# A change to a kernel

A Trainium2 kernel in Tile. Each change is traced through the code before it is run; then its result is given, and at the end why.

## The inputs

From the reference program:

~~~python
D_MODEL = 2048
BATCH = 1
SEQ = 256
DEPTH = 2
GRID_W = 64
CTX_LEN = 256
HD = 64
H_A = 8
D_A = H_A * HD
H_B = 12
HKV_B = 4
D_B = H_B * HD
KV_B = HKV_B * HD
H_C = 6
NOPE_C = 128
ROPE_DIM = 64
QK_C = NOPE_C + ROPE_DIM
V_C = 128
D_C = H_C * V_C
Q_LORA = 768
KV_LORA = 512
D_MIX = D_A + D_B + D_C
N_IN = 3 * D_A + D_B + 2 * KV_B + Q_LORA + KV_LORA + ROPE_DIM + D_MIX
NA_ROWS = 8
NA_COLS = 16
SW_WINDOW = 128
SW_BLOCK = 128
Q_BLOCK = 128
ROPE_BASE = 10000.0
ADA_SCALE = 0.5
EPS = 1e-6
NEG_INF = -1e30
DEPTH_2 = 1
MEM_LEN = 256
SG_CHUNK = 128
SG_GROUPS = 8
SG_WIDTH = D_MODEL // 2
SG_GROUP_DIM = SG_WIDTH // SG_GROUPS
GLA_HEADS = 4
GLA_DK = D_MODEL // 2
GLA_DV = D_MODEL
GLA_HEAD_K = GLA_DK // GLA_HEADS
GLA_HEAD_V = GLA_DV // GLA_HEADS
GLA_GATE_RANK = 16
GLA_TAU = 16.0
GLA_CHUNK = 64
GLA_LOG_DECAY_MIN = -1.0
XA_HEADS = 4
XA_HEAD_DIM = 128
XA_WIDTH = XA_HEADS * XA_HEAD_DIM
D_FF = 5632
CONV_WIDTH = 3
_drawn_inputs = setup_inputs
def setup_inputs(seed=0):
    out = dict(first_inputs(seed))
    for name, value in second_inputs(seed + 1).items():
        if name != "x":
            out[name + "_2"] = value
    return out
def setup_inputs(seed=0):
    import zlib
    import numpy as np
    out = dict(_drawn_inputs(seed))
    spreads = {}
    factors = {'norm_w': 8.0,
     'b_ada': 8.0,
     'qn_a': 8.0,
     'kn_a': 8.0,
     'rpb_a': 8.0,
     'qn_b': 8.0,
     'kn_b': 8.0,
     'sink_b': 8.0,
     'qa_norm': 8.0,
     'kva_norm': 8.0,
     'w_qb': 2.855,
     'qn_c': 8.0,
     'kn_c': 8.0,
     'sg_ln_b_2': 64.0,
     'ffn_conv_b_2': 31.608,
     'pre_norm_mix_2': 7.51,
     'sg_ln_g_2': 8.0,
     'sg_b_2': 8.0,
     'gla_w_gate2_2': 8.0,
     'gla_b_gate_2': 24.45,
     'gla_norm_g_2': 8.0,
     'post_norm_mix_2': 8.0,
     'pre_norm_xa_2': 8.0,
     'mem_norm_g_2': 8.0,
     'post_norm_xa_2': 8.0,
     'pre_norm_ffn_2': 8.0,
     'post_norm_ffn_2': 8.0}
    for name, (base, spread) in spreads.items():
        noise = np.random.default_rng([zlib.crc32(name.encode()), seed]).standard_normal(out[name].shape)
        drawn = base * np.exp(spread * noise) if base else spread * noise
        out[name] = __import__('jax').numpy.asarray(drawn.astype(out[name].dtype))
    for name, factor in factors.items():
        out[name] = (out[name] * factor).astype(out[name].dtype)
    return out
~~~

## The kernel

This version passes the check below. Parts that the changes do not touch are left out, as marked.

~~~python
import math
from contextlib import ExitStack
import numpy as np
import concourse.bass as bass
import concourse.tile as tile
from concourse import mybir
from concourse._compat import with_exitstack
from concourse.masks import make_identity
F32 = mybir.dt.float32
F32R = mybir.dt.float32r
AF = mybir.ActivationFunctionType
OP = mybir.AluOpType
AX = mybir.AxisListType
UNITS = 51
HOLD = 3
# ... lines 16 to 26 left out
for _l in range(2):
    _vt(f"norm{_l}", 16)
# ... lines 29 to 50 left out
def constants():
# ... lines 52 to 57 left out
    qc, kc = 63 - p % 64, np.arange(64)
    st = np.clip(qc - 8, 0, 48)
    put("amask", np.where((kc[None] >= st[:, None]) & (kc[None] < st[:, None] + 16), 0.0, NEG))
# ... lines 61 to 70 left out
    same = p[:, None] // 64 == p[None] // 64
    put("tri", same & (p[:, None] <= p[None]))
    put("stri", same & (p[:, None] > p[None]))
    return out
class Act:
    def __init__(self, T, n, make):
        self.T, self.n, self.make, self.per, self.units = T, n, make, 512 // T, []
        self.limit, self.ahead = -(-n // self.per), 1
    def need(self, u):
        while len(self.units) < min(u + 1, self.limit):
            self.units.append(self.make(len(self.units)))
    def part(self, kt, which):
        u = kt // self.per
        self.need(u + self.ahead)
        o = kt % self.per * self.T
        return self.units[u][which][:, o:o + self.T]
    def tok(self, kt, col):
        return tuple(self.part(kt, w)[:, col * 128:col * 128 + 128] for w in (0, 1))
class Pair:
    def __init__(self, a, b):
        self.a, self.b = a, b
    def tok(self, kt, col):
        return self.a.tok(kt, col) if col < 2 else self.b.tok(kt, col - 2)
# ... lines 94 to 106 stand in the diff
        self.up = ctx.enter_context(tc.tile_pool(name="units", bufs=1))
        self.sm = ctx.enter_context(tc.tile_pool(name="small", bufs=8))
        self.ps = ctx.enter_context(tc.tile_pool(name="psum", bufs=1, space=bass.MemoryType.PSUM))
        self.nu = self.alt = 0
        self.vt = self.const.tile([128, NVT], F32, name="vt")
        nc.scalar.dma_start(self.vt, a["vt"])
        self.cs = self.const.tile([128, NCS], F32, name="cs")
        nc.scalar.dma_start(self.cs, a["cst"])
        self.ident = self.const.tile([128, 128], F32, name="ident")
        make_identity(nc, self.ident)
        self.ones = self.const.tile([128, 128], F32, name="ones")
        nc.vector.memset(self.ones, 1.0)
        self.mhalf = self.const.tile([128, 16], F32, name="mhalf")
        nc.vector.memset(self.mhalf, -0.5)
    def v(self, name, i=0, n=1):
        a = VT[name][0] + i
        return self.vt[:, a:a + n]
    def c(self, name):
        a, n = CS[name]
        return self.cs[:, a:a + n]
    def name(self, n):
        self.nu += 1
        return f"{n}_{self.nu}"
    def U(self, name, dt=F32):
        return self.up.tile([128, 512], dt, name=self.name(name), tag="U", bufs=UNITS)
    def temp(self, name, tag="t2", bufs=3):
        return self.str.tile([128, 512], F32, name=self.name(name), tag=tag, bufs=bufs)
    def B(self, name, tag=None, bufs=2, cols=512, dt=F32):
        return self.bp.tile([128, cols], dt, name=self.name(name), tag=tag or name, bufs=bufs)
    def psum(self, tag, name="p"):
        return self.ps.tile([128, 512], F32, name=self.name(f"{name}{tag}"), tag=tag,
                            bufs={"d": 4, "s": 2, "t": 1, "o": 1}[tag])
# ... lines 139 to 156 stand in the diff
        self.side_credit += self.side_rate
        while self.side_credit >= 1:
            self.side_credit -= 1
# ... lines 160 to 165 stand in the diff
        while len(self.side) > left:
            self.side.pop(0)()
    def rstd(self, ss, n, count):
        nc = self.nc
        ms, r = self.small(n), self.small(n)
        nc.vector.tensor_scalar(ms, ss, 1.0 / count, EPS, op0=OP.mult, op1=OP.add)
        nc.gpsimd.tensor_tensor(r, ms, self.mhalf[:, :n], op=OP.pow)
        return r
    def copy(self, out, in_, scale=None):
        nc = self.nc
        self.alt = (self.alt + 1) % 3
        if self.alt:
            if scale is None:
                nc.scalar.activation(out, in_, AF.Copy)
            elif isinstance(scale, float):
                nc.scalar.activation(out, in_, AF.Copy, scale=scale)
            else:
                nc.scalar.activation(out, in_, AF.Identity, scale=scale)
        elif scale is None:
            nc.vector.tensor_copy(out, in_)
        else:
            nc.vector.tensor_scalar(out, in_, scale, None, op0=OP.mult)
    def split(self, hi, lo, src, pool=False):
        self.nc.scalar.activation(hi, src, AF.Copy)
        (self.nc.gpsimd if pool else self.nc.vector).tensor_tensor(lo, src, hi.bitcast(F32), op=OP.subtract)
    def halves(self, src, new=None):
        hi, lo = (new or self.U)("hi", dt=F32R), (new or self.U)("lo", dt=F32R)
        n = src.shape[-1]
        self.split(hi[:, :n], lo[:, :n], src)
        return hi, lo
    def weights(self, w, k0, kk, pieces):
        nc = self.nc
        N = w.shape[-1]
        raw = self.str.tile([128, 2, 512], F32, name=self.name("raw"), tag="raw", bufs=3)
        o = 0
        for c0, m in pieces:
            nc.sync.dma_start(raw[:, :kk, o:o + m], bass.AP(tensor=w.tensor, offset=w.offset + k0 * 128 * N + c0,
                                                            ap=[[N, 128], [128 * N, kk], [1, m]]))
            o += m
        out = []
        for j in range(kk):
            hi = self.str.tile([128, 512], F32R, name=self.name("hi"), tag="hi", bufs=4)
# ... lines 208 to 210 left out
            out.append((hi, lo))
        return out
    def dense(self, act, kts, w, pieces, cols, evac, what="d"):
# ... lines 214 to 216 left out
        for i in range(0, len(kts), 2):
            ks = kts[i:i + 2]
            wt = self.weights(w, ks[0], len(ks), pieces)
            for (hi, lo), kt in zip(wt, ks):
                first, last = kt == kts[0], kt == kts[-1]
                for t in cols:
                    xh, xl = act.tok(kt, t)
                    nc.tensor.matmul(ps[t][:, :n], lhsT=xh, rhs=hi[:, :n], start=first, stop=False)
# ... lines 225 to 229 left out
    def denseT(self, act, w, pieces, evac, what="e"):
        nc = self.nc
        T, per, nk = act.T, act.per, act.n
        nt = sum(p[1] for p in pieces) // 128
        banks = [self.psum("d", what) for _ in range(-(-nt // per))]
        for k0 in range(0, nk, 2):
            for j, (hi, lo) in enumerate(self.weights(w, k0, min(2, nk - k0), pieces)):
                kt = k0 + j
                xh, xl = act.part(kt, 0), act.part(kt, 1)
                for c in range(nt):
                    s = slice(c * 128, c * 128 + 128)
                    p = banks[c // per][:, c % per * T:c % per * T + T]
                    nc.tensor.matmul(p, lhsT=hi[:, s], rhs=xh, start=kt == 0 and c % per == 0, stop=False,
                                     skip_group_check=True)
                    nc.tensor.matmul(p, lhsT=hi[:, s], rhs=xl, start=False, stop=False, skip_group_check=True)
                    nc.tensor.matmul(p, lhsT=lo[:, s], rhs=xh, start=False, stop=kt == nk - 1, skip_group_check=True)
# ... lines 246 to 257 left out
    def unit(self, T, ks, src, gain=None, rb=None, shift=None, new=None):
        nc = self.nc
        n = len(ks) * T
        pt = self.psum("s", "tr")
        for j, kt in enumerate(ks):
            for t in range(T // 128):
                o = j * T + t * 128
                nc.tensor.transpose(pt[:, o:o + 128], src(kt, t), self.ident)
        if gain is None:
            return self.halves(pt[:, :n], new)
        h = self.temp("h")
        for j, kt in enumerate(ks):
            for s in range(T // 256):
                a = slice(j * T + s * 256, j * T + s * 256 + 256)
                if rb is None:
                    nc.vector.tensor_scalar(h[:, a], pt[:, a], gain(kt, s), None, op0=OP.mult)
                else:
                    nc.vector.scalar_tensor_tensor(h[:, a], pt[:, a], gain(kt, s), rb[:, s * 256:s * 256 + 256],
# ... lines 276 to 278 left out
        return self.halves(h[:, :n], new)
    def rows(self, r, out):
        nc = self.nc
        n = 128 * len(r)
        pt = self.psum("t", "rb")
        for t, x in enumerate(r):
            nc.tensor.matmul(pt[:, t * 128:t * 128 + 128], lhsT=x.to_broadcast([128, 128]), rhs=self.ident,
                             start=True, stop=True, skip_group_check=True)
        nc.vector.tensor_copy(out[:, :n], pt[:, :n])
        return out
    def normT(self, X, gain, shift=None, ss=None):
        nc = self.nc
        T = 128 * len(X)
        per = 512 // T
        rb = self.rows([self.rstd(ss[t] if ss else self.sumsq(X[t]), 1, D) for t in range(len(X))],
                       self.temp("rb", tag="rb", bufs=2))
        src = lambda kt, t: X[t][kt // 4][:, kt % 4 * 128:kt % 4 * 128 + 128]
        return Act(T, NKT, lambda u: self.unit(T, [u * per + i for i in range(per)], src, gain, rb, shift))
    def scores(self, qk, nk, bias=None, mask=None, sink=None):
        nc = self.nc
        S = self.psum("s", "S")
        for i, (a, b) in enumerate(qk):
            nc.tensor.matmul(S[:, :nk], lhsT=a, rhs=b, start=i == 0, stop=bias is None and i == len(qk) - 1,
# ... lines 302 to 309 left out
        nc.vector.tensor_reduce(nm[:, 0:1], S[:, :nk], op=OP.max, axis=AX.X, negate=True)
# ... lines 311 to 313 left out
        nc.scalar.activation(P[:, :nk], S[:, :nk], AF.Exp, bias=nm[:, 0:1], accum_out=nm[:, 1:2])
# ... lines 315 to 318 left out
        nc.vector.tensor_scalar(P[:, :nk], P[:, :nk], nm[:, 3:4], None, op0=OP.mult)
        return P
    def turn(self, P, nk, PT, q):
        pt = self.psum("t", "pT")
        for i in range(nk // 128):
            self.nc.tensor.transpose(pt[:, 128 * i:128 * i + 128], P[:, 128 * i:128 * i + 128], self.ident)
        for i in range(0, nk // 128, 2):
            self.copy(PT[i // 2].rearrange("p (k q) -> p k q", k=2)[:, :, q * 128:q * 128 + 128],
                      pt[:, 128 * i:128 * i + 256].rearrange("p (k q) -> p k q", k=2))
    def PT(self, nk):
        return [self.temp("PT", tag="PT", bufs=6) for _ in range(nk // 256)]
    def values(self, parts, nk):
        nc = self.nc
        po = self.psum("o", "o")
        n = nk // 128
# ... lines 334 to 339 left out
class Block1(K):
# ... lines 341 to 350 left out
    def finish_ada(self, l, k0, n):
        nc = self.nc
        t = self.adaT[l]
        for s in range(2):
            sh, sc = t[:, 0, s, k0:k0 + n], t[:, 1, s, k0:k0 + n]
            nc.vector.tensor_add(sh, sh, self.v(f"shift{l}", k0, n))
            nc.vector.scalar_tensor_tensor(sc, sc, 1.0, self.v(f"scale{l}", k0, n), op0=OP.add, op1=OP.add)
            nc.vector.tensor_mul(sc, sc, self.v(f"norm{l}", k0, n))
    def ada_pe(self, l, k0, n, cst, done):
        nc = self.nc
        w = self.a["w_ada"]
        W = 128 * n
# ... lines 363 to 375 left out
        def end():
            sb = self.temp("ada")
            nc.scalar.activation(sb[:, :W], st[0][:, :W], AF.Copy)
            pt = self.psum("t", "ada")
            for j in range(n):
                nc.tensor.transpose(pt[:, 128 * j:128 * j + 128], sb[:, 128 * j:128 * j + 128], self.ident)
            pv = pt[:, :W].rearrange("p (j h b r) -> p h b r j", j=n, h=2, b=2)
# ... lines 383 to 387 left out
            done()
        return [lambda kt=kt: step(kt) for kt in range(NKT)] + [end]
    def ada_steps(self, l, n, streams):
# ... lines 391 to 409 left out
        def end():
            pt = self.psum("t", "ad")
            for s in streams:
                for j in range(4):
                    nc.tensor.matmul(pt[:, 4 * s + j:4 * s + j + 1], lhsT=st[s][:, 128 * j:128 * j + 128],
# ... lines 415 to 417 left out
            nc.vector.tensor_copy(out, pt[:, 0:4 * ns].rearrange("p (s j) -> p s j", s=ns))
# ... lines 419 to 424 left out
    def gate(self, l, s, n):
        nc = self.nc
        t = self.adaT[l]
        pt = self.psum("t", "gate")
        for j in range(4):
            nc.tensor.matmul(pt[:, 128 * j:128 * j + 128],
                             lhsT=t[:, 2, s, 4 * n + j:4 * n + j + 1].to_broadcast([128, 128]),
                             rhs=self.ident, start=True, stop=True, skip_group_check=True)
        g = self.N("G")
        self.copy(g, pt)
        return g
    def rope_tables(self, l):
# ... lines 437 to 444 left out
        for i, n in enumerate(("qb", "kb", "qc", "kc")):
# ... lines 446 to 462 left out
    def rope(self, out, x, which, t):
        nc = self.nc
        C, S = self.rt[which]
        H = x.shape[1]
        tmp = self.temp("rt")[:, :H * 64]
        hs = x.ap[1][0]
        sw = bass.AP(tensor=x.tensor, offset=x.offset + 16, ap=[list(x.ap[0]), [hs, H], [32, 2], [-16, 2], [1, 16]])
# ... lines 470 to 473 left out
        nc.gpsimd.tensor_tensor(out, out, tmp.rearrange("p (n d) -> p n d", n=H), op=OP.add)
    def head_rstd(self, x, dim, extra=None):
        nc = self.nc
        H, d = x.shape[1], x.shape[2]
        sv = self.temp("sq")[:, :H * d].rearrange("p (n d) -> p n d", n=H)
        nc.scalar.activation(sv, x, AF.Square)
        ss = self.small(H)
        nc.vector.tensor_reduce(ss, sv, op=OP.add, axis=AX.X)
        if extra is not None:
            nc.vector.tensor_scalar(ss, ss, extra, None, op0=OP.add)
        return self.rstd(ss, H, dim)
    def N(self, name):
        return self.B(name, tag="N", bufs=8)
    def toT(self, rows, cols, scales, put):
        nc = self.nc
        W = 512 if max(cols) > 1 else 256
        per = 512 // W
        def go(i0):
            u = self.U("T")
            pt = self.psum("s", "toT")
# ... lines 494 to 508 stand in the diff
        w_in = a["w_in"][l]
        KTS = list(range(NKT))
        T = 128 * len(qcols)
        per = 512 // T
        streams = [0, 1] if both else [0]
        N, V, Q, KK, Yu, Zu = {}, {}, {}, {}, {}, {}
        ready = set()
        def Y(ct):
            if ct // per not in Yu:
                Yu[ct // per] = self.U("Y")
            return Yu[ct // per][:, ct % per * T:ct % per * T + T]
        def to_nat(key):
            def f(t, ps):
                N[key, t] = self.N(key)
                self.copy(N[key, t][:, :ps.shape[-1]], ps)
            return f
        def to_va(t, ps):
            V["va", t] = self.U("va")
            self.copy(V["va", t], ps)
        def vb_part(t, ps):
# ... lines 529 to 531 left out
        def cq_part(o):
            def f(t, ps):
                x = self.B("cqx", bufs=4, cols=256) if o == 0 else self.N("cq")
                self.copy(x[:, :ps.shape[-1]], ps)
                N.setdefault(("cq", t), []).append(x[:, :ps.shape[-1]])
            return f
        def ckv_part(o):
            def f(t, ps):
                n = min(512 - o, ps.shape[-1])
                if ("ckv", t) not in N:
                    N["ckv", t] = [self.N("ckv")]
                self.copy(N["ckv", t][0][:, o:o + n], ps[:, :n])
                if n < ps.shape[-1]:
                    N["kpe", t] = self.B("kpe", bufs=4, cols=64)
                    self.copy(N["kpe", t], ps[:, n:])
            return f
        def multi(*fs):
            def f(t, ps):
                o = 0
                for n, g in fs:
                    g(t, ps[:, o:o + n])
                    o += n
            return f
        def b_evac(key, nq, nk):
            def f(t, ps):
                x = N[key, t] = self.N(key)
                self.copy(x[:, :nq * 64].rearrange("p (g c d) -> p g c d", g=3, c=2),
                          ps[:, :nq * 64].rearrange("p (c g d) -> p g c d", g=3, c=2))
                if nk:
                    self.copy(x[:, nq * 64:(nq + nk) * 64], ps[:, nq * 64:])
            return f
        def normed(x, n):
            xv = x[:, :n * 64].rearrange("p (n d) -> p n d", n=n)
            r = self.head_rstd(xv, 64)
            nc.vector.tensor_tensor(xv, xv, r[:, :, None].to_broadcast([128, n, 64]), op=OP.mult)
            return xv
        def place(g, kinds):
# ... lines 569 to 587 stand in the diff
                    o = self.N("ro")
                    ov = o.rearrange("p (n d) -> p n d", n=8)
                    if nq:
                        self.rope(ov[:, :2 * nq], xv[:, :2 * nq], "qb", t)
                    if nq < nk:
                        self.rope(ov[:, 2 * nq:2 * nk], xv[:, 2 * nq:], "kb", t)
# ... lines 594 to 618 stand in the diff
                kpr[t] = self.B("kpr", bufs=4, cols=64)
                if t < 2:
# ... lines 621 to 626 stand in the diff
            k0, nk, kts = keys(s)
            PTs, P = {}, {}
            def first(hd, q):
                t = 2 * s + q
                kw = {}
                if g == "a":
                    qi, po, ki = hd // 2, hd % 2 * 64, hd // 2
                    if s == 0:
                        H = self.B("H", bufs=3, cols=256)
                        Hv = H.rearrange("p (a b) -> p a b", a=4)
                        rp = a["rp"]
                        for r in range(2):
                            base = ((l * 8 + hd) * 15 + 7 - (2 * t + r)) * 128
                            nc.gpsimd.dma_start(Hv[64 * r:64 * r + 64], bass.AP(
                                tensor=rp.tensor, offset=rp.offset + base, ap=[[1, 64], [128, 4], [1, 64]]))
                        nc.gpsimd.tensor_tensor(Hv, Hv, self.c("amask")[:, None, :].to_broadcast([128, 4, 64]),
                                                op=OP.add)
                        kw["bias"] = H
                else:
                    kv = hd // 3
                    qi, po, ki = kv // 2 * 3 + hd % 3, kv % 2 * 64, kv // 2
# ... lines 648 to 650 left out
                P[hd, q] = self.scores([(Q[g, qi][po:po + 64, t * 128:t * 128 + 128],
                                         KK[g, ki][po:po + 64, k0:k0 + nk])], nk, **kw)
            def second(hd, q):
                if q == 0:
                    PTs[hd] = self.PT(nk)
                self.turn(P.pop((hd, q)), nk, PTs[hd], q)
# ... lines 657 to 661 left out
            def end():
                po = self.values([(64 * i, PTs[2 * m + i], [val(2 * m + i, kt) for kt in kts]) for i in range(2)], nk)
# ... lines 664 to 666 left out
            for hd in (2 * m, 2 * m + 1):
                for q in range(2):
                    st = [lambda hd=hd, q=q: first(hd, q), *self.lag, lambda hd=hd, q=q: second(hd, q)]
                    self.push(*st, *([*self.lag2, end] if hd % 2 and q else []))
        def job_c(hd, s):
            k0, nk, kts = keys(s)
            j, po = hd // 2, hd % 2 * 64
            st, P = {}, {}
            def first(q):
                tt = slice((2 * s + q) * 128, (2 * s + q) * 128 + 128)
                ks = slice(k0, k0 + nk)
                P[q] = self.scores([(Q["c", hd][:, tt], KK["c", hd][:, ks]),
                                    (Q["cr", j][po:po + 64, tt], KK["cr", j][po:po + 64, ks])], nk)
            def second(q):
                if q == 0:
                    st[0] = self.PT(nk)
                self.turn(P.pop(q), nk, st[0], q)
            def end():
                vs = [V[kt // 2, j][:, kt % 2 * 256 + hd % 2 * 128:kt % 2 * 256 + hd % 2 * 128 + 128] for kt in kts]
                p = self.values([(0, st[0], vs)], nk)
                ct = 10 + hd
                o = ct % per * T + 256 * s
                nc.vector.tensor_mul(Y(ct)[:, 256 * s:256 * s + 256], p, Zu[ct // per][:, o:o + 256])
                ready.add((ct, s))
            self.push(lambda: first(0), *self.lag, lambda: second(0))
            self.push(lambda: first(1), *self.lag, lambda: second(1), *self.lag2, end)
        def z_chunk(ct0):
            def evac(banks):
                for i, p in enumerate(banks):
                    u = ct0 // per + i
                    if u * per >= 10:
# ... lines 698 to 700 left out
                    assert all((u * per + k, s) in ready for k in range(per) for s in streams)
# ... lines 702 to 705 left out
        def dn(pieces, cols, evac, what):
            self.dense(h if cols == hcols else hl, KTS, w_in, pieces, cols, evac, what=f"L{l}{what}")
# ... lines 708 to 712 left out
        if both:
            A = lambda i: [(256 * i, 256), (512 + 256 * i, 256)]
            kinds = lambda i: [("q", 2 * i), ("q", 2 * i + 1), ("k", 2 * i), ("k", 2 * i + 1)]
            self.first_products(h, w_in, [([(1024, 512)], to_va, lambda t: V["va", t]),
                                          (A(0), to_nat("a0"), lambda t: N["a0", t]),
                                          (A(1), to_nat("a1"), lambda t: N["a1", t])])
            for i in range(2):
                proc_a(f"a{i}", hcols, kinds(i))
            queue(ja, range(4))
            dn([(2560, 512)], hcols, multi((256, vb_part), (256, cq_part(0))), "vb")
            for i in range(2):
                dn([(1536 + 384 * i, 384), (2304 + 128 * i, 128)], hcols, b_evac(f"b{i}", 6, 2), "b")
                proc_b(f"b{i}", hcols, [("q", 3 * i), ("q", 3 * i + 1), ("q", 3 * i + 2), ("k", i)])
# ... lines 726 to 728 left out
            dn([(3072, 512)], hcols, cq_part(256), "cq")
            lora_norm("cq", qcols, "qa_norm")
            dn([(3584, 288)], hcols, ckv_part(0), "ckv")
            dn([(3872, 288)], hcols, ckv_part(288), "ckv")
            lora_norm("ckv", hcols, "kva_norm")
# ... lines 734 to 737 left out
        else:
            dn([(512, 512)], hcols, to_nat("ka"), "ka")
            proc_a("ka", hcols, [("k", i) for i in range(4)])
            dn([(1024, 512)], hcols, to_va, "va")
            dn([(2304, 512)], hcols, multi((256, to_nat("kb")), (256, vb_part)), "kb")
            proc_b("kb", hcols, [("k", 0), ("k", 1)])
            dn([(3584, 288)], hcols, ckv_part(0), "ckv")
            dn([(3872, 288)], hcols, ckv_part(288), "ckv")
            lora_norm("ckv", hcols, "kva_norm")
            proc_kpe()
            dn([(0, 512)], qcols, to_nat("qa"), "qa")
            proc_a("qa", qcols, [("q", i) for i in range(4)])
            queue(ja, range(4))
            for i in range(2):
                dn([(1536 + 384 * i, 384)], qcols, b_evac(f"qb{i}", 6, 0), "qb")
                proc_b(f"qb{i}", qcols, [("q", 3 * i + k) for k in range(3)])
                queue(jb, range(3 * i, 3 * i + 3))
            dn([(2816, 256)], qcols, cq_part(0), "cq")
            dn([(3072, 512)], qcols, cq_part(256), "cq")
            lora_norm("cq", qcols, "qa_norm")
            z_chunk(12)
            z_chunk(8)
        qsc = 192.0 ** -0.5
        wq, wk = a["w_qb"][l], a["w_kvb"][l]
        def c_put(kind, j):
            def put(i, x):
                (Q if kind == "q" else KK)[("c", 2 * j + i) if i < 2 else ("cr", j)] = x
# ... lines 765 to 773 stand in the diff
                y = self.temp("rq")[:, :128].rearrange("p (n d) -> p n d", n=2) if t < 2 else o
                for b, e, z in ((0, 128, xv[:, :, 0:128]), (128, 192, y)):
# ... lines 776 to 785 stand in the diff
                pv = ps.rearrange("p (n d) -> p n d", n=2)
                self.copy(x[:, :256].rearrange("p (n d) -> p n d", n=2), pv[:, :, 0:128])
                if (t // 2, j) not in V:
                    V[t // 2, j] = self.U("vc")
# ... lines 790 to 813 stand in the diff
            return self.halves(Yu[u])
        act = Act(T, NKT, gated)
        act.ahead = 0
        w_out = a["w_out"][l]
        xo, G_, ss = {}, {}, {}
        for j in range(4):
            def evac(t, ps):
                s = t // 2
                if (s, j) not in G_:
                    G_[s, j] = self.gate(l, s, j)
                tmp = self.temp("ot")
                nc.vector.tensor_tensor(tmp, ps, G_[s, j], op=OP.mult)
                src = x_get(t, j)
                xo[t, j] = x_put(t, j)
                nc.gpsimd.tensor_tensor(xo[t, j], src, tmp, op=OP.add)
                if j == 0:
                    ss[t] = self.small(4)
                nc.scalar.activation(self.temp("sq"), xo[t, j], AF.Square, accum_out=ss[t][:, j:j + 1])
                if both and s == 0:
                    nc.gpsimd.dma_start(self.spill[t * 128:t * 128 + 128, j * 512:j * 512 + 512], xo[t, j])
            self.flush_side(self.side_later + (3 - j) * 8)
            self.dense(act, KTS, w_out, [(512 * j, 512)], qcols, evac, what=f"L{l}out")
        tot = {}
        for t in qcols:
            tot[t] = self.small(1)
            nc.vector.tensor_reduce(tot[t], ss[t], op=OP.add, axis=AX.X)
        return [[xo[t, j] for j in range(4)] for t in qcols], [tot[t] for t in qcols]
    def first_products(self, h, w, chunks):
        h.limit = 0
        parts = [(0, 2), (2, 2), (4, 4), (8, 4), (12, 4)]
        def steps(i):
            k0, n = parts[i]
            def done():
                h.limit = k0 + n
                h.need(k0 + 1)
            return self.ada_pe(0, k0, n, self.cst, done)
        for f in steps(0):
            f()
        side, self.side_rate = self.side_rate, 0.0
        for i, (k0, n) in enumerate(parts):
            if i + 1 < len(parts):
                for f in steps(i + 1):
                    self.push(f)
            self.rate = FIRST / (n * len(chunks))
            for pieces, put, dst in chunks:
# ... lines 859 to 865 stand in the diff
            self.bp = es.enter_context(tc.tile_pool(name="blk1", bufs=1))
            X = []
            for nm in ("x", "ctx"):
                for t in range(2):
                    X.append([self.U("x0") for _ in range(4)])
                    for j in range(4):
                        nc.gpsimd.dma_start(X[-1][j], a[nm][0, t * 128:t * 128 + 128, j * 512:j * 512 + 512])
            self.gains = {}
            gt = self.B("gt", bufs=1, cols=8)
            for l in range(2):
                for i, (n, k, sc) in enumerate((("qn_a", "qa", 0.125), ("qn_b", "qb", 0.125),
                                                ("qn_cn", "qcn", 192.0 ** -0.5), ("qn_cr", "qcr", 192.0 ** -0.5))):
                    g = gt[:, 4 * l + i:4 * l + i + 1]
                    nc.vector.tensor_scalar(g, self.v(f"{n}{l}"), sc, None, op0=OP.mult)
                    self.gains[l, k] = g
                self.gains[l, "ka"] = self.v(f"kn_a{l}")
            self.silu_c()
            self.cst = self.B("cstat", tag="acc").rearrange("p (k m) -> p k m", m=32)
            nc.vector.memset(self.cst, 0.0)
            nc.vector.tensor_copy(self.cst[:, :, 0:2], self.cv.rearrange("p s k -> p k s"))
            def mod(l, o):
# ... lines 887 to 890 left out
            self.spill = es.enter_context(tc.tile_pool(name="spill", bufs=1, space=bass.MemoryType.DRAM)).tile(
                [256, D], F32, name="x1d")
            def xget(l):
                def f(t, j):
                    u = self.B("xo", tag="raw2")
                    src = (a["x" if t < 2 else "ctx"][0], self.spill)[l]
                    nc.gpsimd.dma_start(u, src[t % 2 * 128:t % 2 * 128 + 128, j * 512:j * 512 + 512])
                    return u
                return f
            self.side = sum((self.ada_steps(0, n, [0, 1]) for n in range(8, 12)), [])
            self.side += sum((self.ada_steps(1, n, [0, 1]) for n in range(8)), [])
            self.side_later, self.side_rate = 64, 0.45
# ... lines 903 to 907 left out
            self.side = sum((self.ada_steps(1, n, [0]) for n in range(8, 12)), [])
            self.side_later, self.side_rate = 0, 0.15
            self.rate = 0.75
# ... lines 911 to 913 left out
class Block2(Block1):
    def bcast(self, off, n, new):
        vb = self.a["vb"]
        out = []
        for j in range(0, n, 512):
            t = new("row")
            self.nc.gpsimd.dma_start(t, bass.AP(tensor=vb.tensor, offset=vb.offset + off + j, ap=[[0, 128], [1, 512]]))
            out.append(t)
# ... lines 922 to 924 left out
    def post(self, X, off, out=None):
# ... lines 926 to 928 left out
        ss = [self.small(4) for _ in range(2)]
# ... lines 930 to 935 left out
        def close():
            s2 = [self.small(4) for _ in range(2)]
            tot = []
            rs = []
            for t in range(2):
                s1 = self.small(1)
                nc.vector.tensor_reduce(s1, ss[t], op=OP.add, axis=AX.X)
                rs.append(self.rstd(s1, 1, D))
# ... lines 944 to 950 left out
            if out is None:
                for t in range(2):
                    tot.append(self.small(1))
# ... lines 954 to 956 left out
    def mixer(self, X, ss):
# ... lines 958 to 960 left out
        KTS = list(range(NKT))
# ... lines 962 to 986 left out
        def rank():
            for t in T2:
                pt = self.psum("t", "glr")
                nc.tensor.transpose(pt[:16, :128], glr[t], self.ident)
                nc.vector.tensor_copy(gT[:16, t * 128:t * 128 + 128], pt[:16, :128])
# ... lines 992 to 1001 left out
            nc.vector.tensor_scalar(l, l, 1.0 / 16.0, -1.0, op0=OP.mult, op1=OP.max)
            la[t, j] = l
        self.dense(h, KTS, w, [(8192, 16), (1536, 248)], T2, e_first, what="glr")
        self.push(rank)
        for t in T2:
            for j in range(2):
                self.push(lambda t=t, j=j: decay(t, j))
        self.dense(h, KTS, w, [(1784, 264)], T2, vs_part(1, 248), what="vs")
        ec, en, eb = {}, {}, {}
        dec = self.B("dec", bufs=1, cols=32).rearrange("p (d c) -> p d c", d=8)
        def exps(ch):
            u, o = ch // 2, ch % 2 * 256
            if o == 0:
                ec[u], en[u], eb[u] = self.U("ec"), self.U("en"), self.U("eb")
            pt = self.psum("s", "ex")
            for t in T2:
                nc.tensor.matmul(pt[:, t * 256:t * 256 + 256], lhsT=la[t, ch // 4][:, ch % 4 * 128:ch % 4 * 128 + 128],
                                 rhs=self.cs[:, CS["tri"][0]:CS["tri"][0] + 256], start=True, stop=True,
                                 skip_group_check=True)
            pv = pt.rearrange("p (t k q) -> p k t q", t=2, k=2)
# ... lines 1022 to 1027 stand in the diff
        lg = self.bcast(3 * D, 1024, lambda n: self.B(n, tag="ln", bufs=4))
        lb = self.bcast(3 * D + 1024, 1024, lambda n: self.B(n, tag="ln", bufs=4))
        def sg_norm(t):
            sm = self.small(4)
            for j in range(2):
                nc.vector.tensor_reduce(sm[:, j:j + 1], vs[t, j], op=OP.add, axis=AX.X)
            nc.vector.tensor_add(sm[:, 2:3], sm[:, 0:1], sm[:, 1:2])
            nc.vector.tensor_scalar(sm[:, 3:4], sm[:, 2:3], 1.0 / 1024.0, None, op0=OP.mult)
            for j in range(2):
                nc.vector.tensor_scalar(vs[t, j], vs[t, j], sm[:, 3:4], None, op0=OP.subtract)
            r = self.rstd(self.sumsq([vs[t, 0], vs[t, 1]]), 1, 1024)
            for j in range(2):
                nc.vector.scalar_tensor_tensor(vs[t, j], vs[t, j], r, lg[j], op0=OP.mult, op1=OP.mult)
                nc.gpsimd.tensor_tensor(vs[t, j], vs[t, j], lb[j], op=OP.add)
        sT = {}
        def sg_mix(u):
            pt = self.psum("s", "sg")
            for i in range(2):
                g = 2 * u + i
                for t in T2:
                    o = pt[:, i * 256 + t * 128:i * 256 + t * 128 + 128]
# ... lines 1049 to 1053 left out
            self.copy(sT[u], pt)
        for t in T2:
            self.push(lambda t=t: sg_norm(t))
        for u in range(4):
            self.push(lambda u=u: sg_mix(u))
        V = {}
# ... lines 1060 to 1080 left out
        def gla(hd):
# ... lines 1082 to 1124 left out
            def norm():
                pn = self.psum("t", "gln")
                for t in T2:
                    for i in range(4):
                        o = i % 2 * 256 + t * 128
                        nc.tensor.matmul(pn[:, t:t + 1], lhsT=st["sq", i // 2][:, o:o + 128], rhs=self.ones[:, 0:1],
                                         start=i == 0, stop=i == 3, skip_group_check=True)
                r = self.rstd(pn[:, 0:2], 2, 512)
                st["r"] = r
            def scale():
                r = self.rows([st["r"][:, t:t + 1] for t in T2], self.B("or", bufs=1, cols=256))
# ... lines 1136 to 1138 left out
            self.push(inner, cross, lambda: values(0), lambda: values(1), norm, scale)
# ... lines 1140 to 1142 left out
        for c in range(2):
            def e_u(banks):
                for b, p in enumerate(banks):
# ... lines 1146 to 1148 left out
                    ya.append(self.halves(x))
            self.denseT(h, w, [(512 * c, 512)], e_u, what="u")
        self.flush()
        for c in range(4):
            def e_og(banks):
                for b, p in enumerate(banks):
# ... lines 1155 to 1157 left out
                    yb.append(self.halves(x))
# ... lines 1159 to 1164 left out
        for n in range(4):
# ... lines 1166 to 1172 left out
            def e_p(i):
                def f(banks):
                    for b, p in enumerate(banks):
                        nc.vector.tensor_mul(sg[i, b], p, sg[i, b])
                        if i:
                            x = sg[0, b]
                            nc.vector.tensor_add(x, x, sg[1, b])
                            new = None if n == 0 else lambda name, dt: self.B(name, tag="mT", bufs=12, dt=dt)
                            mT.append(self.halves(x, new))
# ... lines 1182 to 1189 left out
        for u in range(8):
            self.push(lambda u=u: M.need(u))
# ... lines 1192 to 1196 left out
    def memory(self):
        X = []
        for t in range(2):
            X.append([self.U("mem") for _ in range(4)])
# ... lines 1201 to 1203 left out
    def cross(self, X, ss, M):
        nc, a = self.nc, self.a
        T2 = [0, 1]
        KTS = list(range(NKT))
        Kt, Q, V, o = [], [], {}, {}
        def e_k(banks):
            for p in banks:
                Kt.append(self.U("xk"))
                self.copy(Kt[-1], p)
        def e_q(banks):
            for p in banks:
                Q.append(self.U("xq"))
                self.copy(Q[-1], p, 128.0 ** -0.5)
        def e_v(t, ps):
            V[t] = self.U("xv")
# ... lines 1219 to 1223 left out
        def job(hd, q):
            P = {}
            b = hd % 2 * 256
            def first():
# ... lines 1228 to 1232 left out
            self.push(first, second)
# ... lines 1234 to 1236 left out
        self.dense(M, KTS, a["xa_wv_2"], [(0, 512)], T2, e_v, what="xv")
        self.flush()
        units = []
        for u in range(2):
# ... lines 1241 to 1245 left out
            units.append(self.halves(x))
        act = Act(256, 4, units.__getitem__)
        ev, close = self.post(X, D)
        for j in range(4):
            self.dense(act, list(range(4)), a["xa_wo_2"], [(512 * j, 512)], T2, ev(j), what="xo")
        return close()
    def ffn(self, X, ss, out):
# ... lines 1253 to 1255 left out
        for b in range(22):
            def evac(banks):
# ... lines 1258 to 1270 left out
                new = (lambda name, dt: self.B(name, tag="act", bufs=16, dt=dt)) if b < 8 else None
                units.append(self.halves(c[0], new))
# ... lines 1273 to 1275 left out
        for j in range(4):
            self.dense(act, list(range(44)), a["ffn_w_down_2"], [(512 * j, 512)], [0, 1], ev(j), what="down")
        close()
    def block2(self, X, ss, out):
        self.rate = 1.0
# ... lines 1281 to 1284 left out
def host_arrays(inp):
# ... lines 1286 to 1289 left out
    for l in range(2):
        b = f["b_ada"][l].reshape(3, D)
        vt[f"norm{l}"], vt[f"shift{l}"], vt[f"scale{l}"] = col(f["norm_w"][l]), col(b[0]), col(b[1])
# ... lines 1293 to 1343 left out
~~~

## The check

Each version is built for the chip and then run in the instruction-level simulator with its race detector on. The run must end, and the outputs must be finite and agree with the reference within bounds. A version can fail by a data race, a semaphore race, a deadlock, NaN or inf, wrong values, a read of memory that it has not written, or a refusal by the build. The simulator fills memory that was never written with NaN and refuses most reads of bytes that still belong to an earlier tile. Tile gives a tile its slot at its first write; tiles of one tag take their slots in the order in which the code first writes them, while other ready work may be reordered; a deadlock over slots is found when the kernel is built. The race detector takes semaphore waits and drains, with what follows from them, as order. Queue order serves between TensorE's matmuls and transposes, except in the row-tile case below; on another engine it does not order a compute instruction's write after an earlier compute instruction's read, whatever the distance. It also counts as data races, when nothing orders them, two engines on one PSUM bank and 32-partition quadrant, reads included; two matmuls from different row tiles of one tiling mode into one bank and quadrant; and two Pool instructions in which different Q7 cores both read or both write the same 16 partitions, the cores being counted from each operand's start partition. A wait on an engine's compute instruction covers its earlier compute instructions. Most reads of SBUF or PSUM bytes last written under another tensor's name are refused, padding included.

## Change 1, to the kernel above

~~~diff
--- before.py
+++ after.py
@@ -94,13 +94,14 @@
 def wait():
     pass
 class K:
-    rate = 1.0
+    rate = urate = 1.0
     share, nw = 1000000, 0
     lag, lag2 = (wait,), ()
     def __init__(self, ctx, tc, a):
         self.tc, self.nc, self.a = tc, tc.nc, a
         nc = self.nc
         self.jobs, self.running, self.credit = [], [], 0.0
+        self.urgent, self.asked, self.done, self.ucredit = [], 0, 0, 0.0
         self.side, self.side_rate, self.side_credit = [], 0.0, 0.0
         self.const = ctx.enter_context(tc.tile_pool(name="const", bufs=1))
         self.str = ctx.enter_context(tc.tile_pool(name="stream", bufs=3))
@@ -139,18 +140,26 @@
     def small(self, n=16):
         return self.sm.tile([128, 16], F32, name=self.name("sm"), tag="s", bufs=40)[:, :n]
     def push(self, *stages):
-        self.jobs.append(list(stages))
-    def hold(self, n):
-        for _ in range(n - len(self.jobs)):
-            self.push(wait)
-    def advance(self):
-        if self.jobs:
-            self.running.append(self.jobs.pop(0))
+        self.jobs.append((self.asked, list(stages)))
+    def urge(self, first, then=()):
+        new = [*first, *([wait] * HOLD if then else []), *then]
+        self.urgent += new
+        self.asked += len(new)
+    def advance(self, start=True):
+        if start and self.jobs and self.jobs[0][0] <= self.done:
+            self.running.append(self.jobs.pop(0)[1])
         for j in self.running:
             j.pop(0)()
         self.running = [j for j in self.running if j]
+    def hurry(self):
+        self.urgent.pop(0)()
+        self.done += 1
     def tick(self):
-        self.credit += self.rate
+        self.ucredit = min(self.ucredit + self.urate, len(self.urgent))
+        while self.ucredit >= 1:
+            self.ucredit -= 1
+            self.hurry()
+        self.credit = min(self.credit + self.rate, 2.0)
         while self.credit >= 1:
             self.credit -= 1
             self.advance()
@@ -160,6 +169,8 @@
             if self.side:
                 self.side.pop(0)()
     def flush(self):
+        while self.urgent:
+            self.hurry()
         while self.jobs or self.running:
             self.advance()
     def flush_side(self, left=0):
@@ -494,15 +505,13 @@
             for i in range(i0, min(i0 + per, len(rows))):
                 b = (i - i0) * W
                 for t in cols:
-                    nc.tensor.transpose(pt[:, b + t * 128:b + t * 128 + 128], rows[i][t], self.ident)
+                    nc.tensor.transpose(pt[:, b + t * 128:b + t * 128 + 128], rows[i](t), self.ident)
                 for s in range(2):
                     if 2 * s in cols:
                         a = slice(b + s * 256, b + s * 256 + 256)
                         self.copy(u[:, a], pt[:, a], scales[i](s))
                 put(i, u[:, b:b + W])
-        self.hold(HOLD)
-        for i0 in range(0, len(rows), per):
-            self.push(lambda i0=i0: go(i0))
+        return [lambda i0=i0: go(i0) for i0 in range(0, len(rows), per)]
     def layer(self, l, h, hl, hcols, qcols, x_get, x_put):
         nc, a = self.nc, self.a
         both = hcols == qcols
@@ -569,19 +578,22 @@
             def put(i, x):
                 (Q if kinds[i][0] == "q" else KK)[g, kinds[i][1]] = x
             return put
+        def pairs(src, n):
+            return [lambda t, i=i: src[t][:, i * 128:i * 128 + 128] for i in range(n)]
         def proc_a(key, cols, kinds):
             src = {}
-            for t in cols:
+            def norm(t):
                 src[t] = N.pop((key, t))
                 normed(src[t], 2 * len(kinds))
             g = {"q": self.gains[l, "qa"], "k": self.gains[l, "ka"]}
-            self.toT([{t: src[t][:, i * 128:i * 128 + 128] for t in cols} for i in range(len(kinds))], cols,
-                     [lambda s, k=k: g[k] for k, _ in kinds], place("a", kinds))
+            self.urge([lambda t=t: norm(t) for t in cols],
+                      self.toT(pairs(src, len(kinds)), cols, [lambda s, k=k: g[k] for k, _ in kinds],
+                               place("a", kinds)))
         def proc_b(key, cols, kinds):
             src = {}
             nq = sum(k == "q" for k, _ in kinds)
             nk = len(kinds)
-            for t in cols:
+            def norm(t):
                 x = N.pop((key, t))
                 xv = normed(x, 2 * nk)
                 if t < 2:
@@ -594,25 +606,26 @@
                     x = o
                 src[t] = x
             sc = {"q": lambda s: self.gains[l, "qb"] if s else 0.125, "k": lambda s: self.v(f"kn_b{l}") if s else None}
-            self.toT([{t: src[t][:, i * 128:i * 128 + 128] for t in cols} for i in range(nk)], cols,
-                     [sc[k] for k, _ in kinds], place("b", kinds))
+            self.urge([lambda t=t: norm(t) for t in cols],
+                      self.toT(pairs(src, nk), cols, [sc[k] for k, _ in kinds], place("b", kinds)))
         lora, kpr, kss = {}, {}, {}
         def lora_norm(seg, cols, gname):
             src = {}
             n = sum(x.shape[-1] for x in N[seg, cols[0]])
-            for t in cols:
+            def norm(t):
                 xs = N.pop((seg, t))
                 r = self.rstd(self.sumsq(xs), 1, n)
                 for x in xs:
                     nc.vector.tensor_scalar(x, x, r, None, op0=OP.mult)
                 src[t] = [x[:, k:k + 128] for x in xs for k in range(0, x.shape[-1], 128)]
+            self.urge([lambda t=t: norm(t) for t in cols])
             Tl = 128 * len(cols)
             pl = 512 // Tl
             lora[seg] = Act(Tl, n // 128, lambda u: self.unit(
                 Tl, [u * pl + i for i in range(pl)], lambda kt, t: src[cols[t]][kt],
                 lambda kt, s: self.v(f"{gname}{l}", kt)))
         def proc_kpe():
-            for t in hcols:
+            def go(t):
                 x = N.pop(("kpe", t))
                 kss[t] = self.B("kss", bufs=4, cols=1)
                 nc.scalar.activation(self.temp("sq")[:, :64], x, AF.Square, accum_out=kss[t])
@@ -621,6 +634,7 @@
                     self.rope(kpr[t][:, None, :], x[:, None, :], "kc", t)
                 else:
                     nc.vector.tensor_tensor(kpr[t], x, self.kcg, op=OP.mult)
+            self.urge([lambda t=t: go(t) for t in hcols])
         def keys(s):
             return (0, 512, (0, 1, 2, 3)) if s == 0 else (256, 256, (2, 3))
         def job_ab(g, m, s):
@@ -765,9 +779,10 @@
             return put
         def c_q(j):
             self.dense(lora["cq"], list(range(6)), wq, [(384 * j, 384)], qcols, to_nat("qc"), what=f"L{l}qc")
-            sn, sr = {}, {}
-            for t in qcols:
-                x = N.pop(("qc", t))
+            src = {}
+            xs = {t: N.pop(("qc", t)) for t in qcols}
+            def norm(t):
+                x = src[t] = xs[t]
                 xv = x[:, :384].rearrange("p (n d) -> p n d", n=2)
                 r = self.head_rstd(xv, 192)
                 o = x[:, 384:512].rearrange("p (n d) -> p n d", n=2)
@@ -776,10 +791,10 @@
                     nc.vector.tensor_tensor(z, xv[:, :, b:e], r[:, :, None].to_broadcast([128, 2, e - b]), op=OP.mult)
                 if t < 2:
                     self.rope(o, y, "qc", t)
-                sn[t], sr[t] = xv, x[:, 384:512]
             gn, gr = self.gains[l, "qcn"], self.gains[l, "qcr"]
-            self.toT([{t: sn[t][:, i, 0:128] for t in qcols} for i in range(2)] + [sr], qcols,
-                     [lambda s: gn, lambda s: gn, lambda s: gr if s else qsc], c_put("q", j))
+            self.urge([lambda t=t: norm(t) for t in qcols],
+                      self.toT([lambda t: src[t][:, 0:128], lambda t: src[t][:, 192:320], lambda t: src[t][:, 384:512]],
+                               qcols, [lambda s: gn, lambda s: gn, lambda s: gr if s else qsc], c_put("q", j)))
         def c_k(j):
             def evac(t, ps):
                 x = N["kc", t] = self.N("kc")
@@ -790,24 +805,26 @@
                 self.copy(V[t // 2, j][:, t % 2 * 256:t % 2 * 256 + 256].rearrange("p (n d) -> p n d", n=2),
                           pv[:, :, 128:256])
             self.dense(lora["ckv"], list(range(4)), wk, [(512 * j, 512)], hcols, evac, what=f"L{l}kc")
-            sn, sr = {}, {}
-            for t in hcols:
-                x = N.pop(("kc", t))
+            src = {}
+            xs = {t: N.pop(("kc", t)) for t in hcols}
+            def norm(t):
+                x = src[t] = xs[t]
                 xv = x[:, :256].rearrange("p (n d) -> p n d", n=2)
                 r = self.head_rstd(xv, 192, extra=kss[t])
                 nc.vector.tensor_tensor(xv, xv, r[:, :, None].to_broadcast([128, 2, 128]), op=OP.mult)
                 for i in range(2):
                     nc.vector.tensor_scalar(x[:, 256 + 64 * i:320 + 64 * i], kpr[t], r[:, i:i + 1], None, op0=OP.mult)
-                sn[t], sr[t] = xv, x[:, 256:384]
             g = self.v(f"kn_cn{l}")
-            self.toT([{t: sn[t][:, i] for t in hcols} for i in range(2)] + [sr], hcols,
-                     [lambda s: g, lambda s: g, lambda s: None], c_put("k", j))
+            self.urge([lambda t=t: norm(t) for t in hcols],
+                      self.toT(pairs(src, 3), hcols, [lambda s: g, lambda s: g, lambda s: None], c_put("k", j)))
+        self.urate = 2.0
         for j in range(3):
             c_q(j)
             c_k(j)
             queue(job_c, (2 * j, 2 * j + 1))
             if not both and j < 2:
                 z_chunk(4 * j)
+        self.urate = 1.0
         def gated(u):
             if u * per >= 10:
                 self.flush()
@@ -859,7 +876,7 @@
                 evac = put if i == 0 else lambda t, ps: self.nc.vector.tensor_add(dst(t), dst(t), ps)
                 self.dense(h, list(range(k0, k0 + n)), w, pieces, [0, 1, 2, 3], evac, what="L0first")
             self.flush()
-        self.rate, self.side_rate = 1.0, side
+        self.rate, self.side_rate = 1.5, side
     def block1(self):
         nc, a, tc = self.nc, self.a, self.tc
         with ExitStack() as es:
@@ -1022,6 +1039,8 @@
             for dst, k, sc in ((ec, 0, 1.0), (en, 0, -1.0), (eb, 1, 1.0)):
                 nc.scalar.activation(dst[u][:, o:o + 256].rearrange("p (t q) -> p t q", t=2), pv[:, k], AF.Exp, scale=sc)
             nc.vector.tensor_copy(dec[:, ch], ec[u][:, o:o + 256].rearrange("p (c q) -> p c q", c=4)[:, :, 63])
+        self.push(wait)
+        self.push(wait)
         for ch in range(8):
             self.push(lambda ch=ch: exps(ch))
         self.dense(h, KTS, w, [(1024, 512)], T2, vs_part(0, 0), what="vs")
~~~

### Trace

1. Hunks in order.
- `K`: adds `urate`, `urgent`, `asked`, `done`, `ucredit`.
- `push` stamps each job with `asked`. `hold` is removed. `urge` and `hurry` are added. `advance` is gated on `done`. `tick` runs urgent items first and caps `credit` at 2.0.
- `flush` drains `urgent` first.
- `toT` returns closures and `rows[i]` becomes a callable (tags `U`, psum `s`).
- `proc_a` and `proc_b` defer `N.pop` and the norm (tag `N`, bufs 8, including `"ro"`).
- `lora_norm` defers `N.pop` and the filling of `src`. `proc_kpe` defers `kss` and `kpr`.
- `c_q` and `c_k` pop eagerly, defer the norm and use new slices. `urate = 2.0` holds around the loop.
- `first_products` leaves `rate` at 1.5.
- `mixer` gets two `push(wait)` before the `exps` jobs.

2. Tick count. The call to `tick` is not printed. `self.rate = FIRST / (n * len(chunks))` divides by the number of kt times chunks, which matches one tick per kt, so a `dn` over `NKT` = 16 gives 16 ticks. Where the tick sits inside the kt loop is left out.

3. Gate. Can a job start before its Q and K exist? `queue(ja, range(4))` follows two `proc_a` calls. Each adds 4 norms, 3 waits and 4 `go` items (W=512, per=1), so `asked` = 22. `advance` needs `self.jobs[0][0] <= self.done`, so these jobs start only after all 22 have run. `flush` empties `urgent` first, so `done == asked` and its second loop terminates. In Block2 no printed line urges, so stamps equal `done`.

4. Slices. In `c_q`, `xv` is `x[:, :384]` with n=2 and d=192. Head 0 nope is 0:128 and head 1 nope is 192:320, as written, and rope is 384:512. In `c_k`, `pairs(src, 3)` gives 0:128, 128:256 and 256:384, equal to the old `sn[t][:, i]` and `sr`. The `i=i` default binds correctly, and `src[t]` is filled by norms that precede `go` in the FIFO. Engines and operands are unchanged.

5. Key reuse in `N`. The keys `a0`, `a1`, `b0`, `b1`, `ka`, `kb`, `qa`, `qb0`, `qb1`, `cq`, `ckv` and `kpe` are each used once per layer. Only `qc` and `kc` repeat over j, and `xs = {t: N.pop(...)}` pops those eagerly, so no overwrite occurs.

6. Urgent backlog in layer 0 (`both`), at one item per tick.
- 22 items stand before "vb", whose 16 ticks leave 6.
- The b0 dense clears those 6. `proc_b` adds 11.
- They are cleared by the end of the b1 dense, and `proc_b` adds 11.
- The "cq" dense clears them, and `lora_norm` adds 4.
- The ckv denses clear those. `lora_norm("ckv")` adds 4 and `proc_kpe` adds 4.
- Lines 734 to 737 are left out. The else branch places `z_chunk` calls at this point.

7. Can `lora["ckv"]` read `src` before it is filled? That would raise a KeyError at build.
- The cq norms finish two denses earlier, so `c_q(0)` is safe.
- `c_q(0)` has 6 kt at `urate` 2, up to 12 items, which would cover all 8 even if none had run before.
- `c_k(0)` therefore finds `src`, `kss` and `kpr` filled. The kc norms come after the kpe items in the FIFO.
- In layer 1, `z_chunk(12)` and `z_chunk(8)` lie between `lora_norm("cq")` (2 items) and `c_q(0)`. The tail of `denseT` is left out. Its nt matmul structure runs under the same rate scheme, and any two ticks suffice.

8. Slots of tag `N` (8) in layer 0. A cycle needs a tile's last reader to depend on a write that waits for that slot.
- a0 (4) and a1 (4) fill all 8.
- "vb" writes `vb` units and `cqx`, with no `N` in the printed lines.
- After 16 ticks the order a0 norms, waits, a0 go, a1 norms, one wait has run. The a1 `go` items are written during the b0 kt loop, before its evac.
- b0 takes a0's slots (allocations 9 to 12). The two "ro" tiles (13, 14) need a1 slots, whose readers are already written.
- After b0's norms the live set is b0[2], b0[3] and ro×2. All are read by `go` within 11 ticks, before b1's evac (15 to 18).
- cq (4 tiles) is live until its lora units are built in `c_q(0)`, and ckv (4) until `c_k(0)`. That makes 8 live.
- qc (4) is written at the evac of `c_q(0)`, after all 6 cq units were built, so the cq slots are free. This is the same count as before the change.

9. The c loop in layer 0. per is 1 (W=512), so each urge holds 4+3+3 = 10 items.
- `c_k(0)` has 4 ticks, 8 items: the qc norms, the waits and one `go`. Two qc `go` items remain when the kc evac is written.
- kc needs 4 slots. The ckv tiles have been read by their units, so their slots are free and the live set is qc 4 + kc 4.
- Backlog is 12 at `c_q(1)`. Its 6 ticks give 12 items, which exactly clears 2 qc `go` and all 10 kc items. This holds provided the last tick precedes the evac. Even without it, qc0's four slots are free after the first tick.
- `ucredit` capped by `len(self.urgent)` loses nothing here.
- qc1 takes qc0's slots. `c_k(1)` has a backlog of 10 and runs 8, and kc1 takes kc0's slots, all of whose readers are written.
- j=2 repeats this. If only 3 ticks precede the evac, kc0 is still cleared earlier. The pattern closes at 8 live.
- After the loop 12 items remain (2 qc, 10 kc) with 8 `N` tiles live.

10. The out dense. `gate` takes `self.N("G")` at evac. `gated(u)` flushes at u ≥ 10 (per=1) or u ≥ 5 (per=2), inside the first j=0 dense and before its evac, so all `N` readers are written first. `Yu[u]` for u below 10 (per=1) or below 5 (per=2) must be complete without a flush. The a and b jobs were queued many denses earlier. a: 16 jobs, gated open about tick 22. b: 24 jobs. At rate 1.5 they drain before c.

11. Layer 1 at rate 0.75.
- ka has 11 items, cleared in "va".
- kb (4 `N` plus 2 ro) has 4+3+2 = 9 items, cleared in the first ckv dense.
- The 8 ckv and kpe items clear in "qa". With qcols = [0, 1], W=256 and per=2.
- Live tiles are ckv 4 + qa 2, then qb0 2. qa's 7 items finish in the qb0 dense, so ro×2 finds qa's slots free: ckv 4, qb0 2, ro 2 = 8.
- qb1's evac comes after qb0's `go` items (2+3+2).
- The `assert ... in ready` in `z_chunk(8)`, `z_chunk(0)` and `z_chunk(4)` needs the a and b jobs ended. There are 16 a jobs and 24 b jobs. About 90 ticks, or 68 advances, pass after the qa gate opens, and `toT` jobs and holds no longer consume advances. `z_chunk(8)` and `z_chunk(12)` evac code is partly left out.

12. Other tags. `U` (51), `PT` (6) and psum `s` (2) see a denser job start at rate 1.5. Jobs still advance one stage per `advance`, so the live `PT` pattern per advance is unchanged. `go` writes and reads its `s` tile within one closure. The `U` total cannot be formed from the printed lines. The two waits in `mixer` only delay `exps`, which need `la` from earlier jobs.

13. Forecast. No certain fault was found, and Tile supplies all semaphores. The riskiest spot is tag `N` at exactly 8 live in the c loop, closed by `self.urate = 2.0` clearing 12 items in `c_q`. The residual risk is a slot deadlock on `U` or `N`. A pass is expected.

Verdict before the run: it passes the check (chance of passing: 66 in 100).

### Result

The version passed the check.

## Why change 1 passed

A near version deadlocked:

~~~text
DeadlockException: Deadlock detected!
Tile H_3105_13199 (needed by I-13200, InstDMACopy from kernel.py::647) is waiting for a slot of tag 'H' of pool 'blk1' (bufs=3); all of that tag's slots are held by H_3076_13087, H_3083_13119, H_3095_13157.
Tile kc_2054_8721 (needed by I-8722, InstTensorCopy from kernel.py::189) is waiting for a slot of tag 'N' of pool 'blk1' (bufs=8); all of that tag's slots are held by kc_1940_8299, kc_1942_8303, kc_1943_8306, kc_1945_8310, qc_2010_8559, qc_2011_8561, qc_2012_8563, qc_2013_8565.
[cut]
~~~

From that version to this one (the hunks that bear on the fault; 4 others are left out):

~~~diff
--- before.py
+++ after.py
@@ -140,20 +141,24 @@
         return self.sm.tile([128, 16], F32, name=self.name("sm"), tag="s", bufs=40)[:, :n]
     def push(self, *stages):
-        self.jobs.append(list(stages))
+        self.jobs.append((self.asked, list(stages)))
     def urge(self, first, then=()):
-        i, rest = self.urgent, self.jobs[self.urgent:]
-        between = rest[:HOLD] + [[wait] for _ in range(HOLD - len(rest))] if then else []
-        new = [[f] for f in first] + between + [[f] for f in then]
-        self.jobs[i:] = new + (rest[HOLD:] if then else rest)
-        self.urgent = i + len(new)
-    def advance(self):
-        if self.jobs:
-            self.running.append(self.jobs.pop(0))
-            self.urgent = max(0, self.urgent - 1)
+        new = [*first, *([wait] * HOLD if then else []), *then]
+        self.urgent += new
+        self.asked += len(new)
+    def advance(self, start=True):
+        if start and self.jobs and self.jobs[0][0] <= self.done:
+            self.running.append(self.jobs.pop(0)[1])
         for j in self.running:
             j.pop(0)()
         self.running = [j for j in self.running if j]
+    def hurry(self):
+        self.urgent.pop(0)()
+        self.done += 1
     def tick(self):
-        self.credit += max(self.rate, 1.0) if self.urgent else self.rate
+        self.ucredit = min(self.ucredit + self.urate, len(self.urgent))
+        while self.ucredit >= 1:
+            self.ucredit -= 1
+            self.hurry()
+        self.credit = min(self.credit + self.rate, 2.0)
         while self.credit >= 1:
             self.credit -= 1
@@ -811,4 +818,5 @@
             self.urge([lambda t=t: norm(t) for t in hcols],
                       self.toT(pairs(src, 3), hcols, [lambda s: g, lambda s: g, lambda s: None], c_put("k", j)))
+        self.urate = 2.0
         for j in range(3):
             c_q(j)
~~~

The tightest place is tag `N` (`bufs=8`) in the `c_q`/`c_k` loop of layer 0. Each pass urges 20 items: twice 4 norms, 3 waits and 3 `go`. It has 10 ticks (6 + 4), if there is one tick per kt; that call is left out. A `kc` or `qc` tile keeps its slot until the `go` transposes have read it. Four `qc` and four `kc` fill the tag, so the next `self.N("kc")` waits for readers of those tiles; the safe order is to write the readers of the previous `kc` before it, since a cycle needs a reader that depends on the waiting write.

`self.urate = 2.0`, spent in `tick` through `hurry`, runs 20 items per pass. The backlog before `c_q(1)` and before `c_q(2)` is 12, and the 6 ticks of that call clear it.

The near version ran these items through `self.credit += max(self.rate, 1.0)`. Its `urge` also adds 10 entries per call, with three queued jobs or waits in the middle. The hunks shown do not print its `rate`; at 1.5, as in `first_products` here, that is 15 per pass. The backlog before `c_q(1)` is 14 and before `c_q(2)` 19. `c_k(2)` starts with 20 and runs 6, which leaves all three `go` of the earlier `kc` unwritten.

The message matches: `kc_2054_8721` waits for `N`, held by four `kc` and four `qc`. Four `qc` tiles mean layer 0, likely j = 2. The edge that closes the cycle is not in the lines shown, and the wait on `H` is likely downstream. The rule comes from the code's `bufs=8` and the message. The chip was not run.

The trace in hindsight. The forecast was right. Step 9 decided it: backlog 12, 6 ticks at 2 items, 8 tiles of `N` live.

Step 10 miscounts layer 0 with "a: 16 jobs" and "b: 24 jobs". `job_ab` pushes 4 jobs per call, and `streams = [0, 1]` gives 4×4×2 = 32 and 6×4×2 = 48, with `queue` itself left out. The pass shows that the `Yu` units were complete in time.

Step 2 guessed one tick per kt from left-out lines, and steps 6 to 11 rest on it; the near version's holders fit that count. Steps 7 and 11 rested on unprinted parts of `denseT` and `z_chunk`. The pass settles the `U` slots of step 12 and the `ready` assert.

To carry over. When a change defers the readers of a tag's tiles into a queue drained at a fixed rate, count the items added and the items run per loop pass through the last trip. Check that the readers of the old tiles are written before the write that would exceed `bufs`.
